# A change to a kernel

A Trainium2 kernel in raw Bass. Each change is traced through the code before it is run; then its result is given, and at the end why.

## The inputs

From the reference program:

~~~python
D_MODEL = 1024
BATCH = 1
SEQ = 256
DEPTH = 1
DEC_BATCH = 8
DEC_SEQ = 1
PAST_LEN = 2048
PAGE_SIZE = 128
MLA_HEADS = 8
Q_LORA = 256
KV_LORA = 128
QK_NOPE = 128
QK_ROPE = 64
V_HEAD = 128
ROPE_THETA = 10000.0
ATTN_SCALE = (QK_NOPE + QK_ROPE) ** -0.5
Q_BLOCK = 128
GLA_HEADS = 4
GLA_DK = 128
GLA_DV = 256
GLA_RANK = 16
GLA_TAU = 16.0
GLA_CHUNK = 64
N_MEM = 256
MEM_HEADS = 4
MEM_HEAD_DIM = 128
N_EXPERTS = 32
TOP_K = 4
D_FF = 1024
SWIGLU_LIMIT = 7.0
SWIGLU_ALPHA = 1.702
EPS = 1e-6
MLA_V_WIDTH = MLA_HEADS * V_HEAD
GLA_K_WIDTH = GLA_HEADS * GLA_DK
GLA_V_WIDTH = GLA_HEADS * GLA_DV
MEM_WIDTH = MEM_HEADS * MEM_HEAD_DIM
IN_SPLITS = (Q_LORA, KV_LORA, QK_ROPE, GLA_K_WIDTH, GLA_K_WIDTH, GLA_V_WIDTH, GLA_V_WIDTH, GLA_RANK, D_MODEL, D_MODEL)
D_IN = Q_LORA + KV_LORA + QK_ROPE + 2 * GLA_K_WIDTH + 2 * GLA_V_WIDTH + GLA_RANK + 2 * D_MODEL
kernel_name = "hybrid_mla_gla_moe_decode_step"
~~~

The reference program's inputs, by name, type and shape:

~~~text
x_prompt: float32 [1, 256, 1024]
x_sample: float32 [8, 1, 1024]
cache_kv_latent: float32 [1, 160, 128, 128]
cache_k_rope: float32 [1, 160, 128, 64]
state_gla: float32 [1, 8, 4, 128, 256]
cache_mem_k: float32 [1, 8, 256, 4, 128]
cache_mem_v: float32 [1, 8, 256, 4, 128]
page_table: int32 [8, 16]
mem_prompt: float32 [1, 256, 1024]
g_attn: float32 [1, 1024]
w_in: float32 [1, 1024, 5584]
g_q: float32 [1, 256]
g_kv: float32 [1, 128]
w_uq: float32 [1, 256, 1536]
w_uk: float32 [1, 128, 8, 128]
w_uv: float32 [1, 128, 8, 128]
w_a2: float32 [1, 16, 512]
b_a: float32 [1, 512]
g_gla: float32 [1, 256]
w_o_mla: float32 [1, 1024, 1024]
w_o_gla: float32 [1, 1024, 1024]
w_out: float32 [1, 1024, 1024]
g_mem: float32 [1, 1024]
w_mk: float32 [1, 1024, 512]
w_mv: float32 [1, 1024, 512]
g_cross: float32 [1, 1024]
w_mq: float32 [1, 1024, 512]
w_mo: float32 [1, 512, 1024]
g_ffn: float32 [1, 1024]
w_router: float32 [1, 1024, 32]
b_router: float32 [1, 32]
w_gate_up: float32 [1, 32, 1024, 2048]
b_gate_up: float32 [1, 32, 2048]
w_down: float32 [1, 32, 1024, 1024]
b_down: float32 [1, 32, 1024]
g_final: float32 [1024]
~~~

## The kernel

This version passes the check below. Parts that the changes do not touch are left out, as marked.

~~~python
from contextlib import ExitStack
import numpy as np
import concourse.bass as bass
from concourse import mybir
ALU = mybir.AluOpType
ACT = mybir.ActivationFunctionType
F32 = mybir.dt.float32
I32 = mybir.dt.int32
U32 = mybir.dt.uint32
AX = mybir.AxisListType.X
P = 128
D = 1024
KC = D // P
PROMPT, SAMPLE = 256, 8
T = PROMPT + SAMPLE
TILES = [(0, 128), (128, 128), (256, 8)]
H_MLA, NOPE, ROPE, LORA = 8, 128, 64, 128
H_GLA, DK, DV, CH = 4, 128, 256, 64
NCH = PROMPT // CH
H_MEM, NMEM = 4, 256
# ... lines 21 to 24 left out
EPS = 1e-6
# ... lines 26 to 31 left out
C_CQ, C_CKV, C_KR, C_GQ, C_GK, C_GV, C_GG, C_GA, C_ZM, C_ZG = 0, 256, 384, 448, 960, 1472, 2496, 3520, 3536, 4560
GAINS = {"g_attn": 0, "g_mem": 8, "g_cross": 16, "g_ffn": 24, "g_final": 32, "g_q": 40, "g_kv": 42, "g_gla": 43, "b_a": 45}
N_GAINS = 49
# ... lines 35 to 41 left out
A_NORMED, A_TABLE = 19840, 19840 + KC * T
# ... lines 43 to 85 left out
LIN = (["cq0", "cq1", "ckv", "kr", "rotk"] + [f"mk{h}" for h in range(4)] + ["mv0", "mv1"]
# ... lines 87 to 90 left out
       + [f"kv{n}" for n in range(8)] + ["gg6", "gg7", "spick"]
       + [f"go{n}" for n in range(4)]
       + [f"zm{c}" for c in range(8)] + [f"zg{c}" for c in range(8)]
       + [f"om{c}" for c in range(8)] + [f"og{c}" for c in range(8)] + [f"wo{c}" for c in range(8)]
# ... lines 95 to 103 stand in the diff
        + [n for u in range(16) for n in TURN_AT_UNIT.get(u, []) + [f"pt{u}"]]
        + ["ko0", "ko1"] + [f"gt{h}" for h in range(4)]
        + [f"xk{b}_{g}" for b in range(8) for g in range(2)] + ["xp0", "xp1", "xst", "xp2", "xp3"]
        + [f"hn{2 * tt + g}" for g in range(2) for tt in range(3)] + ["cwt"])
TI = {n: i for i, n in enumerate(TURN)}
RING = [("in_a", "kr"), ("mk", "mk3"), ("mv", "mv1"), ("uq", "qr7"), ("gv0", "gv3"), ("gq", "gq3"), ("gk", "gk3"), ("gv1", "gv7"),
        ("uv", "uv7"), ("gg0", "gg3"), ("gg1", "gg7"), ("zm0", "zm3"), ("zm1", "zm7"), ("zg0", "zg3"), ("zg1", "zg7"),
        ("om0", "om3"), ("om1", "om7"), ("og0", "og3"), ("og1", "og7"), ("wo0", "wo3"), ("wo1", "wo7"), ("mq", "mq3"), ("mo", "mo7")]
# ... lines 112 to 119 left out
def build(nc, ins, outs, consts, gains):
# ... lines 121 to 125 left out
    with ctx:
        sems = {}
        def S(name):
            if name not in sems:
                sems[name] = ctx.enter_context(nc.semaphore("s_" + name))
            return sems[name]
        def sb(name, n, dt=F32, p=P):
            return ctx.enter_context(nc.sbuf_tensor(name, [p, n], dt))
        B = [ctx.enter_context(nc.psum_tensor(f"bank{i}", [P, 512], F32)) for i in range(8)]
# ... lines 135 to 139 left out
        gT = sb("gains_t", N_GAINS)
        rstd2 = sb("rstd_two", T)[:].rearrange("p (o t) -> p o t", t=T)
        A = sb("arena", ARENA)
        normed = A[:, A_NORMED:A_NORMED + KC * T]
# ... lines 144 to 148 left out
        ident, ones = con("ident"), con("ones")
# ... lines 150 to 154 left out
        def view(o, n, b=None):
            v = A[:, o:o + n]
            return v if b is None else v.rearrange("p (a b) -> p a b", b=b)
# ... lines 158 to 161 left out
        h_T = resid[:].rearrange("p (c t) -> p c t", t=T)
        n_T = normed.rearrange("p (c t) -> p c t", t=T)
# ... lines 164 to 172 left out
        cq, ckvT, krT, rotk = small(2 * T, T), small(T), small(T), small(T)
        rstd = small(T, T)
# ... lines 175 to 192 left out
        def lin_bank(name):
            return B[LI[name] % 4]
# ... lines 195 to 198 left out
        def turn_bank(name):
            return KEY_BANKS[turn_bank_number(TI[name])]
        def turn_sem(name):
            return S("turned_by_dve" if TI[name] % 2 == 0 else "turned_by_act")
        def turned(eng, name):
            eng.wait_ge(turn_sem(name), TI[name] // 2 + 1)
        def lin_done(eng, name):
            eng.wait_ge(S("product_out"), LI[name] + 1)
        def lin_full(eng, name):
            eng.wait_ge(S("product_full"), LI[name] + 1)
# ... lines 209 to 215 stand in the diff
        x_tok = xview(0, 3072, D)
        m_tok = xview(3072, 2048, D)
# ... lines 218 to 223 stand in the diff
        o_past = xview(7728, 256, 128)
        att = [xview(6144 + 256 * i, 256) for i in range(2)]
        attT = [xview(6656 + 256 * i, 256, 128) for i in range(2)]
        nmx = xview(7168, 48)
        UNITS = [(h, qb, (qb + 1) * 128) for h in range(H_MLA) for qb in range(2)]
        gqT, gkT = view(15408, 1056, T), view(15408 + 1056, 1056, T)
        gla, gb = view(2048, 1056, T), view(2048 + 1056, 1056, T)
# ... lines 231 to 247 left out
        Kx = view(11520, 8192).rearrange("p (b t n) -> p b t n", b=8, t=2)
        KxT = [view(10496 + 1024 * b, 1024, NMEM) for b in range(8)]
        Vx = [xview(1024 * b, 1024, 512) for b in range(8)]
# ... lines 251 to 289 left out
        def hn_parts(i):
            tt, g = i // 2, i % 2
            n = TILES[tt][1]
            src = turn_bank(f"hn{i}")[0:n, :].rearrange("t (p k) -> t k p", k=KC)
            parts = [(0, 0, KC)] if tt < 2 else [(0, 0, 4), (32, 4, KC)]
# ... lines 295 to 298 left out
        def _(sp):
            def into(n, nk, cols):
                return slot(n)[:, 0:nk * cols].rearrange("p (c n) -> p c n", c=nk)
            trunk = {"in_a": (w_cols(w_in, 0, 448), 8, 448), "mk": (w_cols(w_mk, 0, 512), 8, 512), "mv": (w_cols(w_mv, 0, 512), 8, 512),
                     "uq": (w_cols(w_uq, 0, 1536), 2, 1536),
                     "uv": (w_uv[0].rearrange("r h v -> r (h v)")[:, None, :], 1, 1024),
                     "gq": (w_cols(w_in, C_GQ, 512), 8, 512), "gk": (w_cols(w_in, C_GK, 512), 8, 512),
                     "mq": (w_cols(w_mq, 0, 512), 8, 512), "mo": (w_cols(w_mo, 0, 1024), 4, 1024)}
            for half in range(2):
                for name, w, at in (("gv", w_in, C_GV), ("gg", w_in, C_GG), ("zm", w_in, C_ZM), ("zg", w_in, C_ZG),
# ... lines 309 to 318 stand in the diff
                elif before_in_slot(n):
                    lin_full(sp, RING[before_in_slot(n)[-1]][1])
# ... lines 321 to 329 stand in the diff
                sp.dma_start(slot(n).rearrange("p (c n) -> p c n", n=rows.shape[-1]), rows).then_inc(S(f"slot{n}_loaded"), 16)
            def gate_up_of(e, j):
                if isinstance(e, int):
                    return w_gate_up[0, e].rearrange("(p c) n -> p c n", p=P)[:, 2 * j:2 * j + 2, :]
# ... lines 334 to 366 left out
            lin_full(sp, last_reader[2])
            load_expert(2, gate_up_of(0, 2))
            lin_full(sp, "xs")
            load_expert(6, gate_up_of(0, 3))
            lin_full(sp, "xpv1")
            load_expert(4, gate_up_of(1, 0))
# ... lines 373 to 379 stand in the diff
            sp.wait_ge(S("turn_full"), TI["hn5"] + 1)
            for h in range(2):
                load_expert(DOWN_SLOT[h], down_of(0, h))
            loads_of_pass(0)
            sp.wait_ge(S("npass"), 1)
            npass = sp.value_load(whole[0:1, 0:1], min_val=1, max_val=MAX_PASS)
            with sp.If(npass > 1):
# ... lines 387 to 391 left out
            sp.wait_ge(S(f"slot{DOWN_SLOT[0]}_used"), npass * N_DOWN)
            r = GAINS["g_final"]
            sp.dma_start(g_rows, gains[r:r + KC, :].rearrange("(o c) p -> o (c p)", o=1).to_broadcast([P, D])).then_inc(S("g_rows"), 16)
            for tt, (t0, n) in enumerate(TILES):
                dst = y_prompt[0, t0:t0 + n, :] if tt < 2 else y_sample[:, 0, :]
                sp.wait_ge(S("y_rows_out"), tt + 1)
                sp.dma_start(dst, y_tok[0:n, tt, :]).then_inc(S("y_stored"), 16)
            sp.wait_ge(S("y_stored"), 48)
        @block.gpsimd
# ... lines 401 to 406 stand in the diff
            pool.dma_start(b_r[:], b_router).then_inc(S("small_loaded"), 16)
            lat_rows = cache_lat[0].rearrange("n (g t) r -> (n g) (t r)", g=16)
            rope_rows = cache_rope[0].rearrange("n (g t) r -> (n g) (t r)", g=16)
# ... lines 410 to 435 left out
            for n in range(4, 16):
                pool.wait_ge(S("turn_full"), TI[f"K{n - 4}_2"] + 1)
                gather_past(n, True)
            for n in range(16):
                if n < 4:
                    pool.wait_ge(S("turn_full"), TI[f"K{n + 12}_2"] + 1)
# ... lines 442 to 455 left out
                store_state(b)
            pool.wait_ge(S("states_done"), 1)
            pool.dma_start(o_state_p[0, 0].rearrange("h k v -> k h v"), states[:, :, NCH - 1, :]).then_inc(S("state_p_out"), 16)
# ... lines 459 to 468 stand in the diff
            for j in range(4):
                pool.dma_start(b_gu[32 * j:32 * j + 32, :], b_gate_up[0, :, 512 * j:512 * j + 512]).then_inc(S("b_gate_up"), 16)
            pool.wait_ge(S("stored"), 16 * 7)
# ... lines 472 to 474 left out
        def _(pe):
            order = [0, 0]
            def open_bank(name):
                assert LIN[order[0]] == name, name
                order[0] += 1
                if LI[name] >= 4:
                    pe.wait_ge(S("product_out"), LI[name] - 3)
            def lin(name, parts, width, m=P):
                open_bank(name)
                for j, (l, r) in enumerate(parts):
                    mm = nc.tensor.matmul(lin_bank(name)[0:m, 0:width], l, r, start=(j == 0), stop=(j == len(parts) - 1))
                mm.then_inc(S("product_full"), 1)
            def turn(name, parts):
                assert TURN[order[1]] == name, name
                order[1] += 1
                i = TI[name]
                if i == KEY_TURNS[2]:
                    lin_done(pe, "own1")
                earlier = [j for j in range(i) if turn_bank_number(j) == turn_bank_number(i)]
                if earlier:
                    pe.wait_ge(turn_sem(name), earlier[-1] // 2 + 1)
                for at, src in parts:
                    k, m = src.shape[0], src.shape[-1]
                    r = src.base_partition()
                    mm = nc.tensor.transpose(turn_bank(name)[0:m, at:at + k], src, ident[r:r + k, r:r + k])
                mm.then_inc(S("turn_full"), 1)
            def norm(k, src, nchunk, width, groups=1):
                pe.wait_ge(S("squares"), squares_before(k) + 1)
                for g in range(groups):
                    for c in range(nchunk):
                        mm = nc.tensor.matmul(B[4 + g][:, 0:width], ones, src[:, (g * nchunk + c) * width:(g * nchunk + c + 1) * width],
                                              start=(c == 0), stop=(c == nchunk - 1))
                mm.then_inc(S("square_sums"), 1)
            def norm_chunk(k, c, width=T):
                pe.wait_ge(S("squares"), squares_before(k) + c + 1)
                mm = nc.tensor.matmul(B[4][:, 0:width], ones, squares[:, c * width:(c + 1) * width], start=(c == 0), stop=(c == KC - 1))
                if c == KC - 1:
# ... lines 512 to 556 stand in the diff
                lin(f"mv{t}", [(memT[:, k, t * P:(t + 1) * P], w("mv", 8, 512)[:, k, :]) for k in range(KC)], 512)
            norm(4, squares, 1, T)
            normed_done(pe, 3)
            w_ready(pe, "uq")
            for h in range(H_MLA):
                lin(f"qn{h}", [(w("uq", 2, 1536)[:, k, 192 * h:192 * h + 128], cq[:, k, :]) for k in range(2)], T)
# ... lines 563 to 580 left out
            for g in range(2):
# ... lines 582 to 587 left out
                mm.then_inc(S("product_full"), 1)
            turned(pe, "ckvt")
            for g in range(2):
# ... lines 591 to 594 left out
                mm.then_inc(S("product_full"), 1)
# ... lines 596 to 620 left out
            def turn_probs(g):
                pe.wait_ge(S("past_exp"), g + 1)
                for c in range(4):
                    turn(f"P{g}_{c}", [(128 * t, past[:, g, 512 * c + 128 * t:512 * c + 128 * t + 128]) for t in range(4)])
            for q in range(4):
                for j in range(4):
                    turn_keys(4 * q + j)
                turned(pe, f"K{4 * q + 3}_1")
                turned(pe, f"K{4 * q + 3}_2")
                for c in range(2):
# ... lines 631 to 636 stand in the diff
            early(1)
            lin_done(pe, "ga")
            for h in range(H_GLA):
                lin(f"la{h}", [(w_a2_sb[:, 128 * h:128 * h + 128], ga)], T)
# ... lines 641 to 673 left out
            def past_values(i):
# ... lines 675 to 684 left out
                mm.then_inc(S("product_full"), 1)
# ... lines 686 to 731 left out
            for tt in range(2):
                name = f"A{tt}"
                open_bank(name)
                for h in range(H_GLA):
                    for odd in range(2):
                        t0 = P * tt + CH * odd
                        mm = nc.tensor.matmul(lin_bank(name)[CH * odd:CH * odd + CH, CH * h:CH * h + CH], gkT[:, h, t0:t0 + CH],
                                              gqT[:, h, t0:t0 + CH], start=True, stop=True)
                mm.then_inc(S("product_full"), 1)
# ... lines 741 to 745 left out
            for h in range(H_GLA):
                for odd in range(2):
                    open_bank(f"kv{2 * h + odd}")
                for tt in range(2):
                    for odd in range(2):
# ... lines 751 to 753 left out
                        if tt == 1:
                            mm.then_inc(S("product_full"), 1)
# ... lines 756 to 761 left out
            mm.then_inc(S("product_full"), 1)
            pe.wait_ge(S("gla_scores"), 1)
            pe.wait_ge(S("states_done"), 1)
            for tt in range(2):
                for pair in range(2):
# ... lines 767 to 780 left out
                    mm.then_inc(S("product_full"), 1)
# ... lines 782 to 790 left out
            turned(pe, "gt2")
            turned(pe, "gt3")
            pe.wait_ge(S("gla_gated"), 2)
            for half in range(2):
                project([f"og{c}" for c in range(4 * half, 4 * half + 4)], f"og{half}", 8, 512, gla_out)
            pe.wait_ge(S("merged"), 8)
            for c in range(KC):
# ... lines 798 to 804 stand in the diff
            w_ready(pe, "mq")
            for h in range(4):
                open_bank(f"mq{h}")
                for k in range(KC):
                    if h == 0:
                        if k == KC - 1:
                            norm_chunk(5, k)
# ... lines 812 to 814 left out
                mm.then_inc(S("product_full"), 1)
# ... lines 816 to 827 left out
            def sample_scores():
# ... lines 829 to 832 left out
                for g in range(2):
                    for h in range(H_MEM):
                        for j in range(4):
                            a = 32 * (16 * g + 4 * j + h)
                            mm = nc.tensor.matmul(lin_bank("xs")[32 * j:32 * j + 32, 0:NMEM], xq_wide[:, a:a + 32], KxT[4 * g + j][:, h, :],
                                                  start=(g + h == 0), stop=(g + h == 4))
                mm.then_inc(S("product_full"), 1)
            def sample_values(g):
                open_bank(f"xpv{g}")
# ... lines 842 to 848 stand in the diff
            lin_done(pe, "mq1")
            memory_scores(0)
            memory_scores(1)
# ... lines 852 to 871 left out
            mm.then_inc(S("product_full"), 1)
# ... lines 873 to 889 left out
            for tt, (t0, n) in enumerate(TILES):
                open_bank(f"lt{tt}")
                nc.tensor.matmul(lin_bank(f"lt{tt}")[0:n, 0:NE + 1], rstd2[0:64, 0, t0:t0 + n], ident[0:64, 0:NE + 1], start=True, stop=False)
                nc.tensor.matmul(lin_bank(f"lt{tt}")[0:n, 0:NE], ones[0:1, 0:n], b_r[:], start=False, stop=True).then_inc(S("product_full"), 1)
# ... lines 894 to 899 left out
                nc.tensor.matmul(out, con("before"), take[:, tt, :], start=(tt == 0), stop=True)
            for tt in range(3):
                mm = nc.tensor.matmul(lin_bank("rk")[:, 3 * NE:4 * NE], ones, take[:, tt, :], start=(tt == 0), stop=(tt == 2))
            mm.then_inc(S("product_full"), 1)
# ... lines 904 to 938 left out
            def down_rows(n, p, e, at=None):
                pe.wait_ge(S("hT"), n + 1)
                pe.wait_ge(S("y_rows"), 2 * n + 4)
                for k in range(KC):
                    h, c = k // 4, k % 4
                    j = DOWN_SLOT[h] if at is None else at[h]
                    if c == 0:
                        pe.wait_ge(S(f"slot{j}_loaded"), 16 * (p * N_DOWN + e + 1 if at is None else (p + 1) * (NE // 2 + 1) + trunk_loads(j)))
# ... lines 947 to 1023 left out
            for c in range(KC):
                pe.wait_ge(S("added"), npass * (8 * NE // 2) + max(c - 1, 0))
                nc.tensor.matmul(B[5 + c % 2][:, 0:T], y_rows[:, 128 * c:128 * c + 128], wselT, start=True, stop=True).then_inc(S("scattered"), 1)
# ... lines 1027 to 1032 left out
        def _(act):
            order = [0]
            steps = [0]
            def link(ins):
                steps[0] += 1
                ins.then_inc(S("act_step"), 1)
                act.wait_ge(S("act_step"), steps[0])
            def out(name, dst, func=ACT.Copy, m=P, width=T, src=None, **kw):
                assert LIN[order[0]] == name, name
                order[0] += 1
                lin_full(act, name)
                nc.scalar.activation(dst, lin_bank(name)[0:m, 0:width] if src is None else src, func, **kw).then_inc(S("product_out"), 1)
            def gain(c, n, name):
                act.wait_ge(S("resid_added"), KC * n + c + 1)
                nc.scalar.activation(n_T[:, c, :], h_T[:, c, :], ACT.Copy, scale=gT[:, GAINS[name] + c:GAINS[name] + c + 1]).then_inc(S("gained"), 1)
            def turn_out(name, parts):
                assert TI[name] % 2 == 1, name
                act.wait_ge(S("turn_full"), TI[name] + 1)
                for dst, m, (a, b) in parts:
                    ins = nc.scalar.copy(dst, turn_bank(name)[0:m, a:b])
                ins.then_inc(S("turned_by_act"), 1)
# ... lines 1054 to 1074 stand in the diff
            for t in range(2):
                out(f"mv{t}", memv[:, t, :], width=512)
            root(4, rstd)
            for h in range(H_MLA):
                out(f"qn{h}", big2[:, h, :])
            for h in range(H_MLA):
                out(f"qr{h}", big3[0:64, h, :], m=ROPE)
# ... lines 1082 to 1103 left out
            def past_exp(g):
                act.wait_ge(S("past_bias"), g + 1)
                nc.scalar.activation(past_own[:, g:g + 1], past_max[:, g, 4:5], ACT.Exp, bias=past_bias[:, g:g + 1], scale=ATTN_SCALE)
                nc.scalar.activation(past[:, g, :], past[:, g, :], ACT.Exp, bias=past_bias[:, g:g + 1], scale=ATTN_SCALE,
                                     accum_out=past_sum[:, g:g + 1]).then_inc(S("past_exp"), 1)
# ... lines 1109 to 1123 left out
            def early(*numbers):
                for n in numbers:
                    if n < len(EARLY):
                        group, c = EARLY[n][:2], int(EARLY[n][2])
                        dst = {"gv": gvT, "gq": gqT, "gk": gkT}[group]
# ... lines 1129 to 1136 left out
            def decay_step(u):
# ... lines 1138 to 1147 left out
                if u == 7:
                    nc.scalar.activation(ge[:, :, PROMPT:T], gla[:, :, PROMPT:T], ACT.Exp, scale=1.0 / 16).then_inc(S("decays"), 1)
# ... lines 1150 to 1152 left out
                if u == 9:
                    nc.scalar.activation(gb[:, :, 0:PROMPT], gb[:, :, 0:PROMPT], ACT.Exp, scale=-1.0 / 16).then_inc(S("k_factors"), 1)
            def rows_of_unit(u):
                for name in TURN_AT_UNIT.get(u, []):
                    if TI[name] % 2:
                        if name == "ks":
                            dst, m = ks_tok, 8
                        else:
                            n = int(name[1])
                            c, g = n // 2, n % 2
                            dst, m = (v_tok[:, c, 512 * g:512 * g + 512], P) if n < 4 else (vs_tok[:, 512 * g:512 * g + 512], 8)
                        turn_out(name, [(dst, m, (0, 512))])
            def unit_exp(u):
                kw = UNITS[u][2]
                act.wait_ge(S("shifted"), u + 1)
                nc.scalar.activation(att[u % 2][:, 0:kw], att[u % 2][:, 0:kw], ACT.Exp, bias=nmx[:, u:u + 1],
                                     accum_out=nmx[:, 16 + u:17 + u]).then_inc(S("exped"), 1)
# ... lines 1170 to 1175 left out
            for u in range(16):
# ... lines 1177 to 1181 left out
                for name in AT_UNIT.get(u, []):
# ... lines 1183 to 1187 left out
                    else:
                        out(name, big2[:, :, PROMPT + 4 * i:PROMPT + 4 * i + 4],
                            src=lin_bank(name)[:, 0:32].rearrange("p (j h) -> p h j", j=4))
# ... lines 1191 to 1195 left out
            nc.scalar.activation(gla_junk[:, 0:DV], SCORE_BANK[:, 0:DV], ACT.Square, accum_out=gla_sum[:, 8:9]).then_inc(S("o_sample_squared"), 1)
# ... lines 1197 to 1203 left out
            nc.scalar.activation(o_smp, SCORE_BANK[:, 0:DV], ACT.Copy, scale=gla_scale[:, 8:9]).then_inc(S("o_sample"), 1)
# ... lines 1205 to 1212 left out
            out("spick", gla_out.rearrange("p (h j) t -> p j h t", j=2)[:, :, :, PROMPT:T],
                src=lin_bank("spick")[:, 0:64].rearrange("p (j h b) -> p j h b", j=2, h=H_GLA))
            for n in range(4):
                tt, pair = n // 2, n % 2
                lin_full(act, f"go{n}")
                for j in range(2):
                    i = 2 * n + j
                    nc.scalar.activation(gla_junk[:, DV * i:DV * i + DV], lin_bank(f"go{n}")[:, DV * j:DV * j + DV], ACT.Square,
                                         accum_out=gla_sum[:, i:i + 1]).then_inc(S("gla_squared"), 1)
# ... lines 1222 to 1224 left out
            for c in range(KC):
                out(f"zm{c}", sig_zm[:, c, :], ACT.Sigmoid)
                if c == 3:
                    for h in range(H_GLA):
                        if TI[f"gt{h}"] % 2:
                            act.wait_ge(S("turn_full"), TI[f"gt{h}"] + 1)
                            for j in range(2):
                                ins = nc.scalar.activation(gla_out[:, 2 * h + j, 0:PROMPT], turn_bank(f"gt{h}")[:, DV * j:DV * j + DV], ACT.Copy,
                                                           scale=gT[:, GAINS["g_gla"] + j:GAINS["g_gla"] + j + 1])
                            ins.then_inc(S("turned_by_act"), 1)
# ... lines 1235 to 1278 left out
            def rows_out(g):
                for tt in range(3):
                    i = 2 * tt + g
                    if TI[f"hn{i}"] % 2:
                        act.wait_ge(S("turn_full"), TI[f"hn{i}"] + 1)
                        for dst, src in hn_parts(i):
                            ins = nc.scalar.copy(dst, src)
                        ins.then_inc(S("turned_by_act"), 1)
# ... lines 1287 to 1302 left out
            def gathered(g):
                act.wait_ge(S("gathered"), g + 1)
                for half in range(2):
                    nc.scalar.copy(xg[:, 4 * half:4 * half + 4, :].rearrange("p a b -> p (a b)"), B[2 + 3 * half][:]).then_inc(S("x_pair"), 1)
            def hidden_out(n):
                act.wait_ge(S("hidden_turned"), n + 1)
                nc.scalar.copy(hT.rearrange("p a b -> p (a b)"), B[3][:]).then_inc(S("hT"), 1)
            def sigmoid(n):
                act.wait_ge(S("gate"), n + 1)
                nc.scalar.activation(sg, gate, ACT.Sigmoid, scale=1.702).then_inc(S("sigmoid"), 1)
# ... lines 1313 to 1320 left out
            def expert_pair(q, p, first):
# ... lines 1322 to 1332 left out
                nc.scalar.copy(wselT, B[6][:, 0:T]).then_inc(S("weights_copied"), 1)
# ... lines 1334 to 1349 left out
            for g in range(2):
                for tt, (_, n) in enumerate(TILES):
                    i = 3 * g + tt
                    act.wait_ge(S("sum_rows"), i + 1)
                    nc.scalar.activation(y_junk[0:n, i, :], Y_BANK[tt][g][0:n, :], ACT.Square, scale=float(D ** -0.5),
                                         accum_out=y_mean[0:n, 2 * tt + g:2 * tt + g + 1]).then_inc(S("sum_squared"), 1)
            for tt, (_, n) in enumerate(TILES):
                act.wait_ge(S("inverse"), 7 + tt)
                nc.scalar.activation(y_mean[0:n, 6 + tt:7 + tt], y_mean[0:n, 6 + tt:7 + tt], ACT.Sqrt).then_inc(S("rstd"), 1)
            assert order[0] == len(LIN)
        @block.vector
        def _(dve):
            V = nc.vector
            steps = [0]
            def link(ins):
                steps[0] += 1
                ins.then_inc(S("dve_step"), 1)
                dve.wait_ge(S("dve_step"), steps[0])
            def turn_out(name, parts):
                assert TI[name] % 2 == 0, name
                dve.wait_ge(S("turn_full"), TI[name] + 1)
                for dst, m, (a, b) in parts:
                    ins = V.tensor_copy(dst, turn_bank(name)[0:m, a:b])
                ins.then_inc(S("turned_by_dve"), 1)
            def square(src, dst):
                V.tensor_tensor(dst, src, src, ALU.mult).then_inc(S("squares"), 1)
# ... lines 1376 to 1382 stand in the diff
                V.reciprocal(rs[:, :, 0:width], rs[:, :, 0:width]).then_inc(S("inverse"), 1)
                dve.wait_ge(S("rstd"), k)
                for c in range(nchunk * groups):
                    r = GAINS[gain] + c % nchunk
                    V.scalar_tensor_tensor(out=dst[:, c, :], in0=src[:, c, :], scalar=gT[:, r:r + 1], in1=rs[:, c // nchunk, 0:width],
                                           op0=ALU.mult, op1=ALU.mult).then_inc(S("normed"), 1)
            def inverse_of_mean(heads):
# ... lines 1390 to 1396 stand in the diff
            def flat(v):
                return v.rearrange("p a b -> p (a b)")
            def bc(v, shape):
                return v.to_broadcast(shape)
            V.memset(krT[64:128, :], 0.0)
# ... lines 1402 to 1425 stand in the diff
            lin_done(dve, "rotk")
            V.tensor_tensor(krT[0:64, :], krT[0:64, :], con("cos", 64), ALU.mult)
            link(V.tensor_tensor(rotk[0:64, :], rotk[0:64, :], con("sin", 64), ALU.mult))
            V.tensor_tensor(krT[0:64, :], krT[0:64, :], rotk[0:64, :], ALU.add).then_inc(S("k_roped"), 1)
            square(ckvT, squares[:, 0:T])
            scale_by_rms(4, ckvT[:, None, :], ckvT[:, None, :], "g_kv", 1, T, LORA, rstd)
            turn_out("mkt0", [(squares[:, 0:512], P, (0, 512))])
# ... lines 1433 to 1436 left out
            V.tensor_tensor(big3[0:64], big3[0:64], big5[0:64], ALU.add).then_inc(S("q_roped"), 1)
# ... lines 1438 to 1454 left out
            def past_offset(g):
# ... lines 1456 to 1458 left out
                V.tensor_scalar(past_bias[:, g:g + 1], past_bias[:, g:g + 1], ATTN_SCALE, None, ALU.mult).then_inc(S("past_bias"), 1)
# ... lines 1460 to 1463 left out
            def past_total(g):
                dve.wait_ge(S("past_exp"), g + 1)
                link(V.tensor_tensor(past_sum[:, g:g + 1], past_sum[:, g:g + 1], past_own[:, g:g + 1], ALU.add))
                V.reciprocal(past_inv[:, g:g + 1], past_sum[:, g:g + 1]).then_inc(S("past_inv"), 1)
            def past_out(g):
# ... lines 1469 to 1473 left out
                V.tensor_scalar(o_past[:, g, :], o_past[:, g, :], past_inv[:, g:g + 1], None, ALU.mult).then_inc(S("o_past"), 1)
# ... lines 1475 to 1489 left out
            def unit_scores(u):
                h, qb, kw = UNITS[u]
                dve.wait_ge(S("scores"), u + 1)
                if u >= 2:
                    dve.wait_ge(S("turn_full"), TI[f"pt{u - 2}"] + 1)
# ... lines 1495 to 1499 left out
            def unit_probs(u):
# ... lines 1501 to 1504 left out
                V.tensor_scalar(s, s, nmx[:, 32 + u:33 + u], None, ALU.mult).then_inc(S("probs"), 1)
# ... lines 1506 to 1509 left out
            def recurrence_step(u):
# ... lines 1511 to 1513 left out
                if u in (4, 5):
                    for h in (2 * u - 8, 2 * u - 7):
                        V.tensor_tensor_scan(gb[:, h, 0:PROMPT], con("carry"), gla[:, h, 0:PROMPT], 0.0, ALU.mult, ALU.add).then_inc(S("cumulated"), 1)
# ... lines 1517 to 1526 left out
                if u == 10:
                    lin_done(dve, "gk3")
                    dve.wait_ge(S("k_factors"), 1)
                    V.tensor_tensor(gtmp[:, :, pr], gtmp[:, :, pr], gkT[:, :, pr], ALU.mult).then_inc(S("gla_kout"), 1)
                if u == 11:
                    V.tensor_tensor(gkT[:, :, pr], gkT[:, :, pr], gb[:, :, pr], ALU.mult).then_inc(S("gla_qk"), 1)
                if u in (12, 13):
                    turned(dve, "ks")
                    for b in range(4 * u - 48, 4 * u - 44):
                        V.tensor_scalar(k_rows[:, b, :], ks_tok, ident[64:72, 64 + b:65 + b], None, ALU.mult).then_inc(S("k_rows"), 1)
# ... lines 1537 to 1539 left out
                for name in TURN_AT_UNIT.get(u, []):
                    if TI[name] % 2 == 0:
                        if name == "ks":
                            dst, m = ks_tok, 8
                        else:
                            n = int(name[1])
                            c, g = n // 2, n % 2
                            dst, m = (v_tok[:, c, 512 * g:512 * g + 512], P) if n < 4 else (vs_tok[:, 512 * g:512 * g + 512], 8)
# ... lines 1548 to 1555 left out
            for b in range(8):
# ... lines 1557 to 1560 left out
                for h in range(4):
                    ins = V.scalar_tensor_tensor(out=st[:, h, :], in0=st[:, h, :], scalar=ge[:, h, t:t + 1],
# ... lines 1563 to 1569 left out
            V.tensor_tensor(AT3, AT3, bc(con("upto")[:, None, :], [P, 8, CH]), ALU.mult).then_inc(S("gla_scores"), 1)
# ... lines 1571 to 1574 left out
            for c in range(1, NCH):
                for h in range(4):
                    ins = V.scalar_tensor_tensor(out=states[:, h, c, :], in0=states[:, h, c - 1, :], scalar=ge[:, h, CH * c + CH - 1:CH * c + CH],
# ... lines 1578 to 1595 left out
            for h in range(H_GLA):
                if TI[f"gt{h}"] % 2 == 0:
                    dve.wait_ge(S("turn_full"), TI[f"gt{h}"] + 1)
                    for j in range(2):
                        ins = V.scalar_tensor_tensor(out=gla_out[:, 2 * h + j, 0:PROMPT], in0=turn_bank(f"gt{h}")[:, DV * j:DV * j + DV],
# ... lines 1601 to 1707 left out
            for tt in range(3):
                ins = V.tensor_tensor(which[:, tt], bc(con("count")[:, None, 0:NE], each[:1] + each[2:]), bc(top_f[:, tt, :, None], each[:1] + each[2:]), ALU.is_equal)
# ... lines 1710 to 1719 left out
            for tt in range(3):
                ins = V.tensor_tensor(which[:, tt], which[:, tt], bc(e4[:, tt, :, None], each[:1] + each[2:]), ALU.mult)
# ... lines 1722 to 1805 left out
            def rows_of_result(tt, n):
                dve.wait_ge(S("rstd"), 7 + tt)
                for g in range(2):
                    a = slice(512 * g, 512 * g + 512)
                    ins = V.scalar_tensor_tensor(out=y_tok[0:n, tt, a], in0=Y_BANK[tt][g][0:n, :], scalar=y_mean[0:n, 6 + tt:7 + tt],
# ... lines 1811 to 1823 left out
def kernel(**inputs):
# ... lines 1825 to 1827 left out
    arrays, ins = {}, []
    for name in [n for n in _INS if n not in GAINS]:
        a = np.ascontiguousarray(inputs[name])
        arrays[f"in_{name}"] = a
        ins.append(nc.dram_tensor(f"in_{name}", a.shape, mybir.dt.from_np(a.dtype), kind="ExternalInput").ap())
    rows = np.concatenate([np.ascontiguousarray(inputs[name]).reshape(-1, P) for name in GAINS])
    arrays["in_gains"] = rows
    gains = nc.dram_tensor("in_gains", rows.shape, F32, kind="ExternalInput").ap()
# ... lines 1836 to 1842 left out
~~~

## The check

Each version is built for the chip and then run in the instruction-level simulator with its race detector on. The run must end, and the outputs must be finite and agree with the reference within bounds. A version can fail by a data race, a semaphore race, a deadlock, NaN or inf, wrong values, a read of memory that it has not written, or a refusal by the build. The simulator fills memory that was never written with NaN and refuses most reads of bytes that still belong to an earlier tile.

## Change 1, to the kernel above

~~~diff
--- before.py
+++ after.py
@@ -95,9 +95,9 @@
        + [f"mq{h}" for h in range(4)] + ["xs", "xh0", "xh1", "xh2", "xpv0", "xpv1", "xh3", "xpick"]
        + [f"mo{c}" for c in range(8)] + ["lg", "lt0", "lt1", "lt2", "rk"])
 LI = {n: i for i, n in enumerate(LIN)}
-NORM_CHUNKS = {1: KC, 2: KC, 3: 2, 4: 1, 5: 0, 6: 0}
-BY_CHUNK = (1, 2, 5, 6)
-TURN = ([f"x{c}" for c in range(8)] + ["gains0", "gains1", "uk0", "uk1"] + [f"m{c}" for c in range(8)]
+NORM_CHUNKS = {1: 1, 2: 0, 3: 2, 4: 1, 5: 0, 6: 0}
+BY_CHUNK = (5, 6)
+TURN = (["gains0", "gains1"] + [f"m{c}" for c in range(8)] + ["uk0", "uk1"]
         + ["mkt0", "mkt1", "ckvt", "krt"]
         + [f"K{n}_{g}" for n in range(12) for g in range(3)] + [f"P0_{c}" for c in range(4)]
         + [f"K{n}_{g}" for n in range(12, 16) for g in range(3)] + [f"P1_{c}" for c in range(4)]
@@ -209,7 +209,7 @@
         def normed_done(eng, k, c=None):
             eng.wait_ge(S("normed"), sum(NORM_CHUNKS[j] for j in range(1, k)) + (NORM_CHUNKS[k] if c is None else c + 1))
         def squares_before(k):
-            return sum(KC if j in BY_CHUNK else 1 for j in range(1, k))
+            return sum(KC if j in BY_CHUNK else 1 for j in range(3, k))
         def w_ready(eng, name):
             n = RI[name]
             eng.wait_ge(S(f"slot{RING_SLOT[n]}_loaded"), 16 * (len(before_in_slot(n)) + 1))
@@ -218,6 +218,9 @@
         memT = xview(5120, 2048, NMEM)
         gain_rows = view(4160 + 512, 128)
         wuk = view(10496, 1024)
+        X_BANK = [B[i] for i in (0, 1, 2, 3, 7, 4, 5, 6)]
+        row_sums = view(14806, 5)
+        square_junk = [view(a, 1024) for a in (8384, 9408, 16432, 17456, 11520)]
         lat = [xview(1024 * i, 1024, 128) for i in range(4)]
         rop = [xview(4096 + 512 * i, 512) for i in range(4)]
         pv = xview(7216, 512, 128)
@@ -309,10 +312,10 @@
                                     ("om", w_o_mla, 0), ("og", w_o_gla, 0), ("wo", w_out, 0)):
                     trunk[f"{name}{half}"] = (w_cols(w, at + 512 * half, 512), 8, 512)
             sp.dma_start(C[:], consts[:, 0:KEPT]).then_inc(S("units_loaded"), 16)
+            sp.dma_start(gain_rows[0:N_GAINS, :], gains).then_inc(S("gains_loaded"), 16)
             for tt, (t0, n) in enumerate(TILES):
                 src = x_prompt[0, t0:t0 + n, :] if tt < 2 else x_sample[:, 0, :]
                 sp.dma_start(x_tok[0:n, tt, :], src).then_inc(S("x_loaded"), 16)
-            sp.dma_start(gain_rows[0:N_GAINS, :], gains).then_inc(S("gains_loaded"), 16)
             for n, (name, _) in enumerate(RING):
                 if name == "zm0":
                     sp.wait_ge(S("kv_sample"), 8)
@@ -321,9 +324,9 @@
                 src, nk, cols = trunk[name]
                 sp.dma_start(into(RING_SLOT[n], nk, cols), src).then_inc(S(f"slot{RING_SLOT[n]}_loaded"), 16)
                 if name == "in_a":
+                    sp.dma_start(m_tok, mem_prompt[0].rearrange("(t p) d -> p t d", p=P)).then_inc(S("mem_loaded"), 16)
                     sp.dma_start(table, consts[:, KEPT:]).then_inc(S("const_loaded"), 16)
                     sp.dma_start(wuk, w_uk[0].rearrange("r h n -> r (h n)")).then_inc(S("uk_loaded"), 16)
-                    sp.dma_start(m_tok, mem_prompt[0].rearrange("(t p) d -> p t d", p=P)).then_inc(S("mem_loaded"), 16)
             def load_expert(n, rows, used=None):
                 if used is not None:
                     sp.wait_ge(S(f"slot{n}_used"), used)
@@ -373,7 +376,7 @@
             load_expert(5, gate_up_of(1, 1))
             lin_full(sp, last_reader[0])
             load_expert(0, gate_up_of(1, 2))
-            sp.wait_ge(S("square_sums"), 6)
+            sp.wait_ge(S("square_sums"), 5)
             sp.wait_ge(S("stored"), 16 * 7)
             load_expert(7, gate_up_of(1, 3))
             lin_full(sp, "lg")
@@ -401,6 +404,7 @@
         def _(pool):
             pool.dma_start(pages[0:16, 0:8].bitcast(I32), page_table.rearrange("b j -> j b"), allow_slow_non_contiguous=True)\
                 .then_inc(S("pages_loaded"), 16)
+            pool.wait_ge(S("x_loaded"), 48)
             pool.dma_start(w_ga.rearrange("p (c n) -> p c n", c=KC), w_cols(w_in, C_GA, 16)).then_inc(S("small_loaded"), 16)
             pool.dma_start(w_a2_sb, w_a2[0]).then_inc(S("small_loaded"), 16)
             pool.dma_start(w_r.rearrange("p (c n) -> p c n", c=KC), w_router[0].rearrange("(c p) n -> p c n", p=P)).then_inc(S("small_loaded"), 16)
@@ -459,10 +463,10 @@
             pool.wait_ge(S("state_p_out"), 16)
             lin_full(pool, "og0")
             for b in range(8):
-                pool.dma_start(Kx[:, b], mem_k_in[0, b].rearrange("(t p) h d -> p t (h d)", p=P)).then_inc(S(f"xkeys{b}"), 16)
+                pool.dma_start(Kx[:, b], mem_k_in[0, b].rearrange("(t p) h d -> p t (h d)", p=P)).then_inc(S(f"memory{b}"), 16)
             lin_full(pool, "wo7")
             for b in range(8):
-                pool.dma_start(Vx[b], mem_v_in[0, b].rearrange("(t p) h d -> p t (h d)", p=P)).then_inc(S(f"xvalues{b}"), 16)
+                pool.dma_start(Vx[b], mem_v_in[0, b].rearrange("(t p) h d -> p t (h d)", p=P)).then_inc(S(f"memory{b}"), 16)
             lin_full(pool, "xpv0")
             pool.wait_ge(S("y_rows"), 4)
             pool.dma_start(y_rows[0:32, :], b_down[0]).then_inc(S("b_down"), 16)
@@ -512,45 +516,58 @@
                     mm.then_inc(S("square_sums"), 1)
             def w(name, nk, cols):
                 return slot(RING_SLOT[RI[name]])[:, 0:nk * cols].rearrange("p (c n) -> p c n", c=nk)
-            def project(names, ring_name, nk, cols, rhs, width=T, m=P, first=0, norm_of_rhs=None):
+            def project(names, ring_name, nk, cols, rhs, width=T, m=P, first=0):
                 w_ready(pe, ring_name)
                 for j, name in enumerate(names):
                     a = first + m * j
                     open_bank(name)
                     for k in range(nk):
-                        if norm_of_rhs is not None and j == 0:
-                            normed_done(pe, norm_of_rhs, k)
                         mm = nc.tensor.matmul(lin_bank(name)[0:m, 0:width], w(ring_name, nk, cols)[:, k, a:a + m], rhs[:, k, 0:width],
                                               start=(k == 0), stop=(k == nk - 1))
                     mm.then_inc(S("product_full"), 1)
             pe.wait_ge(S("units_loaded"), 16)
-            pe.wait_ge(S("x_loaded"), 48)
-            for c in range(KC):
-                turn(f"x{c}", [(t0, x_tok[0:n, tt, c * P:(c + 1) * P]) for tt, (t0, n) in enumerate(TILES)])
-                if c >= 3:
-                    norm_chunk(1, c - 3)
             pe.wait_ge(S("gains_loaded"), 16)
             turn("gains0", [(0, gain_rows[0:32, :])])
             turn("gains1", [(0, gain_rows[32:N_GAINS, :])])
-            for c in range(5, KC):
-                norm_chunk(1, c)
+            pe.wait_ge(S("x_loaded"), 48)
+            for c in range(KC):
+                if c >= 6:
+                    turned(pe, f"gains{c - 6}")
+                for tt, (t0, n) in enumerate(TILES):
+                    mm = nc.tensor.transpose(X_BANK[c][:, t0:t0 + n], x_tok[0:n, tt, c * P:(c + 1) * P], ident[0:n, 0:n])
+                mm.then_inc(S("x_turned"), 1)
+            def input_product(name, a, m):
+                pe.wait_ge(S("x_copied"), LI[name] + 1)
+                open_bank(name)
+                for k in range(KC):
+                    if name == "cq0":
+                        pe.wait_ge(S("x_gained"), k + 1)
+                    mm = nc.tensor.matmul(lin_bank(name)[0:m, 0:T], w("in_a", 8, 448)[:, k, a:a + m], n_T[:, k, :], start=(k == 0), stop=(k == KC - 1))
+                mm.then_inc(S("product_full"), 1)
+            w_ready(pe, "in_a")
+            input_product("cq0", 0, P)
+            input_product("cq1", P, P)
+            input_product("ckv", C_CKV, P)
+            pe.wait_ge(S("x_copied"), KC)
+            pe.wait_ge(S("rstd"), 1)
+            for tt, (t0, n) in enumerate(TILES):
+                mm = nc.tensor.matmul(B[4][:, t0:t0 + n], row_sums[0:n, tt:tt + 1].to_broadcast([n, P]), ident[0:n, 0:n], start=True, stop=True)
+            mm.then_inc(S("square_sums"), 1)
+            input_product("kr", C_KR, ROPE)
+            pe.wait_ge(S("mem_scaled"), 1)
+            for c in range(KC):
+                turn(f"m{c}", [(128 * t, m_tok[:, t, c * P:(c + 1) * P]) for t in range(2)])
             pe.wait_ge(S("pages"), 1)
             pe.wait_ge(S("const_loaded"), 16)
             nc.tensor.matmul(SCORE_BANK[:, 0:8], con("spread", 16), pages[0:16, 8:16], start=True, stop=True).then_inc(S("page_rows"), 1)
             pe.wait_ge(S("uk_loaded"), 16)
             for g in range(2):
                 turn(f"uk{g}", [(128 * j, wuk[:, (4 * g + j) * 128:(4 * g + j + 1) * 128]) for j in range(4)])
-            pe.wait_ge(S("mem_loaded"), 16)
-            for c in range(KC):
-                turn(f"m{c}", [(128 * t, m_tok[:, t, c * P:(c + 1) * P]) for t in range(2)])
-            project(["cq0", "cq1"], "in_a", 8, 448, n_T, norm_of_rhs=1)
-            for c in range(KC):
-                norm_chunk(2, c, NMEM)
-            project(["ckv"], "in_a", 8, 448, n_T, first=256)
-            lin("kr", [(w("in_a", 8, 448)[:, k, C_KR:C_KR + ROPE], n_T[:, k, :]) for k in range(KC)], T, ROPE)
             lin_done(pe, "kr")
             lin("rotk", [(con("rot", 64), krT[0:64, :])], T, ROPE)
-            project([f"mk{h}" for h in range(4)], "mk", 8, 512, memT, NMEM, norm_of_rhs=2)
+            turned(pe, "m6")
+            turned(pe, "m7")
+            project([f"mk{h}" for h in range(4)], "mk", 8, 512, memT, NMEM)
             norm(3, squares, 2, T)
             w_ready(pe, "mv")
             for t in range(2):
@@ -631,6 +648,7 @@
                     past_scores(2 * q, c)
                 if q == 2:
                     turn_probs(0)
+            normed_done(pe, 1)
             early(0)
             pe.wait_ge(S("small_loaded"), 64)
             lin("ga", [(w_ga[:, 16 * k:16 * k + 16], n_T[:, k, :]) for k in range(KC)], T, 16)
@@ -798,7 +816,7 @@
                 project([f"wo{c}"], f"wo{c // 4}", 8, 512, mla_out, first=128 * (c % 4))
                 if c >= 2:
                     norm_chunk(5, c - 2)
-                pe.wait_ge(S(f"xkeys{c}"), 16)
+                pe.wait_ge(S(f"memory{c}"), 16)
                 for g in range(2):
                     turn(f"xk{c}_{g}", [(NMEM * i + P * t, Kx[:, c, t, P * (2 * g + i):P * (2 * g + i) + P]) for i in range(2) for t in range(2)])
             norm_chunk(5, 6)
@@ -842,7 +860,7 @@
                 for t in range(2):
                     for j in range(4):
                         if t == 0:
-                            pe.wait_ge(S(f"xvalues{4 * g + j}"), 16)
+                            pe.wait_ge(S(f"memory{4 * g + j}"), 32)
                         mm = nc.tensor.matmul(lin_bank(f"xpv{g}")[32 * j:32 * j + 32, :], xsT[:, t, 32 * j:32 * j + 32],
                                               Vx[4 * g + j][:, t, :], start=(t == 0), stop=(t == 1))
                 mm.then_inc(S("product_full"), 1)
@@ -1054,21 +1072,35 @@
             def root(k, dst):
                 act.wait_ge(S("inverse"), k)
                 nc.scalar.activation(dst, dst, ACT.Sqrt).then_inc(S("rstd"), 1)
+            turn_out("gains1", [(gT[:, 32:N_GAINS], P, (0, N_GAINS - 32))])
+            turned(act, "gains0")
+            for c in range(KC):
+                act.wait_ge(S("x_turned"), c + 1)
+                nc.scalar.activation(n_T[:, c, :], X_BANK[c][:, 0:T], ACT.Copy, scale=gT[:, GAINS["g_attn"] + c:GAINS["g_attn"] + c + 1])\
+                    .then_inc(S("x_gained"), 1)
+            def square_rows(i, src, n):
+                nc.scalar.activation(square_junk[i][0:n, :], src, ACT.Square, scale=float(D ** -0.5), accum_out=row_sums[0:n, i:i + 1])\
+                    .then_inc(S("token_sums"), 1)
+            def root_of_rows(k, parts):
+                act.wait_ge(S("inverse"), k)
+                for cols, n in parts:
+                    ins = nc.scalar.activation(row_sums[0:n, cols], row_sums[0:n, cols], ACT.Sqrt)
+                ins.then_inc(S("rstd"), 1)
+            act.wait_ge(S("x_loaded"), 48)
+            for tt, (_, n) in enumerate(TILES):
+                square_rows(tt, x_tok[0:n, tt, :], n)
+            root_of_rows(1, [(slice(0, 2), P), (slice(2, 3), SAMPLE)])
+            act.wait_ge(S("mem_loaded"), 16)
+            for t in range(2):
+                square_rows(3 + t, m_tok[:, t, :], P)
+            root_of_rows(2, [(slice(3, 5), P)])
             for c in range(1, KC, 2):
-                turn_out(f"x{c}", [(h_T[:, c, :], P, (0, T))])
-            turn_out("gains1", [(gT[:, 32:N_GAINS], P, (0, N_GAINS - 32))])
-            act.wait_ge(S("square_sums"), 1)
+                act.wait_ge(S("turn_full"), TI[f"m{c}"] + 1)
+                nc.scalar.activation(memT[:, c, :], turn_bank(f"m{c}")[:, 0:NMEM], ACT.Copy, scale=gT[:, GAINS["g_mem"] + c:GAINS["g_mem"] + c + 1])\
+                    .then_inc(S("turned_by_act"), 1)
             turn_out("uk1", [(ukT[:, 512:1024], P, (0, 512))])
-            root(1, rstd)
-            for c in range(1, KC, 2):
-                turn_out(f"m{c}", [(memT[:, c, :], P, (0, NMEM))])
-            for c in range(2):
-                out(f"cq{c}", cq[:, c, :])
-            out("ckv", ckvT)
-            act.wait_ge(S("rope_cleared"), 1)
-            out("kr", krT[0:64, :], m=ROPE)
+            order[0] += 4
             out("rotk", rotk[0:64, :], m=ROPE)
-            root(2, rstd[:, :, 0:NMEM])
             for h in range(4):
                 out(f"mk{h}", memk[:, h, :], width=NMEM)
             root(3, rstd)
@@ -1376,7 +1408,7 @@
             def square_chunk(src, c, width):
                 V.tensor_tensor(squares[:, c * width:(c + 1) * width], src, src, ALU.mult).then_inc(S("squares"), 1)
             def scale_by_rms(k, src, dst, gain, nchunk, width, dim, rs, groups=1):
-                dve.wait_ge(S("square_sums"), k)
+                dve.wait_ge(S("square_sums"), k - 1)
                 for g in range(groups):
                     ins = V.tensor_scalar(rs[:, g, 0:width], B[4 + g][:, 0:width], 1.0 / dim, EPS, ALU.mult, ALU.add)
                 link(ins)
@@ -1390,7 +1422,7 @@
                 link(V.tensor_scalar(gla_scale[:, heads], gla_sum[:, heads], 1.0 / DV, EPS, ALU.mult, ALU.add))
                 V.reciprocal(gla_scale[:, heads], gla_scale[:, heads]).then_inc(S("gla_inverse"), 1)
             def inverse_of_squares(k, dim, rs):
-                dve.wait_ge(S("square_sums"), k)
+                dve.wait_ge(S("square_sums"), k - 1)
                 link(V.tensor_scalar(rs, B[4][:, 0:T], 1.0 / dim, EPS, ALU.mult, ALU.add))
                 V.reciprocal(rs, rs).then_inc(S("inverse"), 1)
                 dve.wait_ge(S("rstd"), k)
@@ -1402,24 +1434,42 @@
             V.memset(big3[64:128, :, :], 0.0).then_inc(S("rope_cleared"), 1)
             dve.wait_ge(S("pages_loaded"), 16)
             V.tensor_copy(pages[0:16, 8:16], pages[0:16, 0:8].bitcast(I32)).then_inc(S("pages"), 1)
+            turn_out("gains0", [(gT[:, 0:32], P, (0, 32))])
             for c in range(KC):
-                if c % 2 == 0:
-                    turn_out(f"x{c}", [(h_T[:, c, :], P, (0, T))])
-                turned(dve, f"x{c}")
-                square_chunk(h_T[:, c, :], c, T)
-            turn_out("gains0", [(gT[:, 0:32], P, (0, 32))])
+                dve.wait_ge(S("x_gained"), c + 1)
+                V.tensor_copy(h_T[:, c, :], X_BANK[c][:, 0:T]).then_inc(S("x_copied"), 1)
+            def inverse_of_rows_at_start(tiles, parts):
+                dve.wait_ge(S("token_sums"), tiles)
+                for cols, n in parts:
+                    ins = V.tensor_scalar(row_sums[0:n, cols], row_sums[0:n, cols], EPS, None, ALU.add)
+                link(ins)
+                for cols, n in parts:
+                    ins = V.reciprocal(row_sums[0:n, cols], row_sums[0:n, cols])
+                ins.then_inc(S("inverse"), 1)
+            def input_out(name, dst, m=P):
+                lin_full(dve, name)
+                V.tensor_tensor(dst, lin_bank(name)[0:m, 0:T], rstd2[0:m, 0, :], ALU.mult).then_inc(S("product_out"), 1)
+            inverse_of_rows_at_start(3, [(slice(0, 2), P), (slice(2, 3), SAMPLE)])
+            dve.wait_ge(S("square_sums"), 1)
+            link(V.tensor_copy(rstd2[:, 0, :], B[4][:, 0:T]))
+            input_out("cq0", cq[:, 0, :])
+            input_out("cq1", cq[:, 1, :])
+            input_out("ckv", ckvT)
+            inverse_of_rows_at_start(5, [(slice(3, 5), P)])
+            dve.wait_ge(S("rstd"), 2)
+            for t in range(2):
+                ins = V.tensor_scalar(m_tok[:, t, :], m_tok[:, t, :], row_sums[:, 3 + t:4 + t], None, ALU.mult)
+            ins.then_inc(S("mem_scaled"), 1)
+            input_out("kr", krT[0:64, :], ROPE)
+            for c in range(0, KC, 2):
+                dve.wait_ge(S("turn_full"), TI[f"m{c}"] + 1)
+                V.tensor_scalar(memT[:, c, :], turn_bank(f"m{c}")[:, 0:NMEM], gT[:, GAINS["g_mem"] + c:GAINS["g_mem"] + c + 1], None, ALU.mult)\
+                    .then_inc(S("turned_by_dve"), 1)
             dve.wait_ge(S("page_rows"), 1)
             for i in range(2):
                 V.tensor_scalar(idx[:, i, :], SCORE_BANK[:, 0:8], con("within")[:, i:i + 1], 2.0, ALU.add, ALU.mult).then_inc(S("idx"), 1)
             turn_out("uk0", [(ukT[:, 0:512], P, (0, 512))])
-            turned(dve, "gains1")
-            scale_by_rms(1, h_T, n_T, "g_attn", KC, T, D, rstd)
-            for c in range(KC):
-                if c % 2 == 0:
-                    turn_out(f"m{c}", [(memT[:, c, :], P, (0, NMEM))])
-                turned(dve, f"m{c}")
-                square_chunk(memT[:, c, :], c, NMEM)
-            scale_by_rms(2, memT, memT, "g_mem", KC, NMEM, D, rstd)
+            V.tensor_tensor(n_T, n_T, bc(rstd2, [P, KC, T]), ALU.mult).then_inc(S("normed"), 1)
             lin_done(dve, "cq1")
             square(flat(cq), squares[:, 0:2 * T])
             scale_by_rms(3, cq, cq, "g_q", 2, T, 256, rstd)
~~~

### Trace

1. Hunks in order.
   - `NORM_CHUNKS`, `BY_CHUNK`, `TURN`: the x turns leave; gains, m, uk are reordered.
   - `squares_before` counts from 3.
   - New views: `X_BANK` (banks 0,1,2,3,7,4,5,6), `row_sums`, five `square_junk`.
   - SP: gains before x; m_tok before the tables; wait `square_sums` 5.
   - Pool: a wait on `x_loaded` 48; key and value loads both post `memory{b}`.
   - PE: x transposed into eight banks (`x_turned`), `input_product`, a row-sum matmul into B[4], m turns, uk turns, `normed_done(pe, 1)`.
   - PE: `memory{c}` 16 for keys, 32 for values.
   - ACT: gained copies (`x_gained`), row squares (`token_sums`), roots, odd m chunks.
   - DVE: `x_copied`, row inverses, `input_out`, `mem_scaled`, even m chunks, one in-place multiply of `n_T`; `square_sums` waits become k - 1.

2. Do the norm counts still meet? `square_sums` gets 1 from the three broadcast matmuls, then norm 3 gives 2, norm 4 gives 3, norms 5 and 6 give 4 and 5. `scale_by_rms(3)` waits 2 and SP waits 5, so they match. `inverse` and `rstd` still rise 1, 2 (row form), 3 and on. `squares_before(3)` is 0 and `squares_before(5)` is 2, equal to the two remaining `square` calls for cq and ckv. `normed_done(pe, 3)` is 1+0+2 = 3, which the single multiply plus two q chunks supply.

3. X banks. c = 0 goes to B[0], c = 4 to B[7], c = 6 to B[5], c = 7 to B[6]. For c = 6 and 7 PE waits `turned(pe, f"gains{c - 6}")`. The `KEY_BANKS` definition is left out; those two waits fit gains0 in B[5] and gains1 in B[6]. ACT reads X_BANK[c] after `x_turned` c+1, and DVE reads the same bank only after `x_gained` c+1, so the readers do not collide. cq0 reuses B[0] after `x_copied` 1, kr reuses B[3] after 4. B[4], the bank of c = 5, is rewritten only after `pe.wait_ge(S("x_copied"), KC)`. The m turns follow that wait, so they meet drained banks.

4. Can `product_out` be incremented out of order now that DVE posts the first four? DVE waits `lin_full` for cq0, cq1, ckv, kr, giving 1 to 4. ACT posts rotk as the fifth, and PE issues rotk only after `lin_done(pe, "kr")`, value 4. `order[0] += 4` leaves ACT at LIN[4], rotk. The two producers are chained.

5. Is there a cycle? ACT: gains1, then `turned(act, "gains0")`, which DVE supplies before its copy loop. ACT's first root needs `inverse` 1, which DVE posts after eight copies and three `token_sums`. PE's broadcast needs `rstd` 1. DVE then waits `square_sums` 1, takes cq0, cq1, ckv, and reaches `inverse` 2; ACT supplies `rstd` 2 after `mem_loaded`. `mem_scaled` comes before DVE's wait for kr, while PE issues kr before waiting `mem_scaled`. PE's m turns are drained by ACT and DVE in the same order, then page_rows, uk, rotk. No loop closes.

6. Values and operands. Square with scale D^-0.5 sums to the mean; EPS, reciprocal and square root follow. The matmul of a broadcast row_sums column with ident puts token t's factor on every partition, in column t. cq, ckv and kr are multiplied by it on output. `n_T` is scaled in place only after DVE waited kr full, when all four unscaled products have finished reading. Later use waits `normed_done(pe, 1)`. Memory rows are scaled before transposition and gained after it. Only one PSUM input appears in each new DVE operation.

7. Removed waits. `rope_cleared` went with ACT's kr output; DVE now writes rows 0:64, while its memset covers 64:128. `turned(dve, "gains1")` went, but DVE waits `x_gained`, which ACT posts after its gains1 copy in queue order. `mem_loaded` left PE; ACT waits it and the chain runs through `token_sums` and `mem_scaled`. The wait `turned(pe, "m7")` together with m6 covers all of memT. `idx` is posted after page_rows, which now follows the m turns, so gathers driven by idx cannot precede the reads of m_tok.

8. New memory. `row_sums` and the junk views lie in the arena; 9408 to 10432 ends before wuk at 10496. `small` and the base of `xview` are left out, so their overlap with 11520 to 12544, 14806 and 16432 to 18480 cannot be computed from the printed lines.

9. `memory{b}` has two producers: `Kx[:, b]` after og0 and `Vx[b]` after `lin_full(pool, "wo7")`. Is the second always issued after PE has passed the wait for 16? For c = 0, PE waits `memory0` right after projecting wo0, well before wo7, so wo7 full implies that wait has passed. A middle trip, c = 3, is the same. At c = 6 the wait precedes wo7 too.

10. The last trip differs. PE runs `project([f"wo{c}"], ...)` with c = 7, which posts wo7's `product_full`; then `norm_chunk(5, 5)`, which must itself wait for squares; then `pe.wait_ge(S("memory7"), 16)`. Pool is released by that same `product_full` and issues Vx[0] to Vx[7]. Nothing on Pool waits for Kx[7] to finish, and nothing makes it follow PE's wait. Increments from Vx[7] can therefore arrive while the wait for 16 is still open.

11. Could queue order rescue it? Both loads come from Pool, but the Trainium skill's DMA page says that a DMA's engines finish independently and post separate increments, and that two in-flight DMAs sharing a semaphore can satisfy a threshold with the later one's completions. So 16 can be part keys and part values, and the turns xk7_0 and xk7_1 may read unlanded Kx[7]. Separate `xkeys7` and `xvalues7` excluded this before. The 32 wait itself is sound, being the total of both loads.

12. Weighing: the start-up rewrite holds together in its printed counts, banks and order, with unseen arena offsets left over. The defect is the shared `memory7`: its wait for 16 is unordered with the second load's increments, in the program's structure whatever the timing. For b below 7 PE's order protects it. The forecast is a semaphore race reported on `memory7`.

Verdict before the run: it fails with a semaphore race (chance of passing: 14 in 100).

### Result

The version failed with a semaphore race.

~~~text
SemaphoreRace: Pool (I-870) increments semaphore 170:s_memory7 from 16 to 32 and is not ordered after PE (I-2971)'s wait for it >= 16, which can be met by Pool (I-861) (incremented it to 16) and also by this update: on hardware the wait may pass after either.
~~~

## Trying a fix

Step 10 found it: Pool (I-861) is the `Kx[:, 7]` load, Pool (I-870) the `Vx[7]` load, PE (I-2971) the wait for 16 on `memory7`. The value load must follow the key load's completion; a Pool wait for 16 supplies that and keeps the shared semaphore.

~~~diff
--- before.py
+++ after.py
@@ -467,4 +467,5 @@
             lin_full(pool, "wo7")
             for b in range(8):
+                pool.wait_ge(S(f"memory{b}"), 16)
                 pool.dma_start(Vx[b], mem_v_in[0, b].rearrange("(t p) h d -> p t (h d)", p=P)).then_inc(S(f"memory{b}"), 16)
             lin_full(pool, "xpv0")
~~~

Each value load now issues after its key load's full 16, so its increments are ordered after all those that PE's wait counts, even if PE has not passed it. Pool waits only for loads it issued earlier, so no cycle or changed count arises. The 32 total stays. The remaining risk is a later fault, such as arena overlap behind left-out offsets, that the first report hid; it looks small. Chance of passing: 87 in 100.

The patched version passed the check.

The run confirms that Pool's wait for 16 before each value load removes the race on `memory7`; the patched version was not run on a chip. The patch cures the fault: `Vx[7]` is issued only once `Kx[:, 7]` has landed. It gives up the overlap of those two loads and keeps the shared semaphore. For b = 0 to 6 PE's waits, passed before wo7, had already given the order.

## Why change 1 failed

The deciding rule is the message's, completed by the rule for waits for at least a count: a later increment that could also meet the wait must be ordered after the wait or after the increments that the wait counted. Before the change, `xkeys{b}` had no second producer, so neither order was needed. By the Trainium skill's DMA page a chip could be harmed too: xk7_0 may then transpose stale keys.

The trace in hindsight. The forecast of the trace was right. Step 10 decided it, with `memory7` as the one index left open; step 9 correctly cleared the c values below 7, and step 11 gave the chip's reason. Step 3 (the `KEY_BANKS` definition) and step 8 (the bases of `small` and `xview`) rested on left-out lines. The patched version, which only adds Pool's wait before each value load, passed the check, so the start-up rewrite and those overlaps raise no objection there; that says nothing about a chip.

To carry over. When two loads are merged onto one semaphore with waits at 16 and 32, check for the last index too that the second load is issued only after the consumer's wait for 16 has passed, or after the first load's full 16 has arrived. A post made earlier in the same loop trip, before that wait, shows neither.
